# A change to a kernel

A Trainium2 kernel in Tile for eight cores. Each change is traced through the code before it is run; then its result is given, and at the end why.

## The inputs

From the reference program:

~~~python
D_MODEL = 2048
BATCH = 1
SEQ = 512
DEPTH = 1
CHUNK = 64
PLE_DIM = 256
D_MIX = D_MODEL
RET_WIDTH = D_MIX // 2
DIFF_WIDTH = D_MIX - RET_WIDTH
RET_HEADS = 8
RET_DV = RET_WIDTH // RET_HEADS
RET_DK = RET_DV // 2
DIFF_HEADS = 8
DIFF_DV = DIFF_WIDTH // DIFF_HEADS
DIFF_DH = DIFF_DV // 2
Q_BLOCK = 128
ROPE_BASE = 10000.0
EPS = 1e-6
RET_Q_COLS = RET_HEADS * RET_DK
RET_K_COLS = RET_HEADS * RET_DK
RET_V_COLS = RET_WIDTH
RET_G_COLS = RET_WIDTH
DIFF_Q_COLS = DIFF_HEADS * 2 * DIFF_DH
DIFF_K_COLS = DIFF_HEADS * 2 * DIFF_DH
DIFF_V_COLS = DIFF_WIDTH
DIFF_G_COLS = DIFF_WIDTH
D_IN = RET_Q_COLS + RET_K_COLS + RET_V_COLS + RET_G_COLS + DIFF_Q_COLS + DIFF_K_COLS + DIFF_V_COLS + DIFF_G_COLS
kernel_name = 'hybrid_retention_diffattn_layer'
F32 = jnp.float32
_first_inputs = setup_float32
_narrow_inputs = setup_float32
~~~

The reference program's inputs, by name, type and shape, before any split over the cores:

~~~text
x: bfloat16 [1, 512, 2048]
p: bfloat16 [1, 1, 512, 256]
attn_norm: bfloat16 [1, 2048]
w_in: bfloat16 [1, 2048, 7168]
ret_gn: bfloat16 [1, 1024]
diff_qn: bfloat16 [1, 64]
diff_kn: bfloat16 [1, 64]
diff_lq1: bfloat16 [1, 64]
diff_lk1: bfloat16 [1, 64]
diff_lq2: bfloat16 [1, 64]
diff_lk2: bfloat16 [1, 64]
diff_subln: bfloat16 [1, 128]
w_out: bfloat16 [1, 2048, 2048]
ple_norm: bfloat16 [1, 2048]
w_ple_gate: bfloat16 [1, 2048, 2048]
w_ple_proj: bfloat16 [1, 256, 2048]
~~~

## The kernel

This version passes the check below.

~~~python
import math
import numpy as np
import ml_dtypes
import concourse.bass as bass
from concourse import mybir
F32 = mybir.dt.float32
BF = mybir.dt.bfloat16
AF = mybir.ActivationFunctionType
OP = mybir.AluOpType
AX = mybir.AxisListType
P = 128
S = 512
D = 2048
NT = S // P
NK = D // P
EPS = 1e-6
LAM_INIT = 0.8 - 0.6 * math.exp(-0.3 * 0)
NEG = -1.0e30
GROUPS = [list(range(8))]
def input_shard_spec():
    return {}
def _rope_pack():
    selq = np.zeros((128, 128), np.float32)
    rotq = np.zeros((128, 128), np.float32)
    selk = np.zeros((128, 128), np.float32)
    rotk = np.zeros((128, 128), np.float32)
    for a in range(64):
        selq[a, a] = 1.0
        selk[64 + a, a] = 1.0
    for a in range(32):
        rotq[a + 32, a] = -1.0
        rotq[a, a + 32] = 1.0
        rotk[64 + a + 32, a] = -1.0
        rotk[64 + a, a + 32] = 1.0
    inv_freq = 10000.0 ** (-np.arange(32, dtype=np.float64) / 32)
    ang = np.arange(S, dtype=np.float64)[None, :] * inv_freq[:, None]
    cos = np.tile(np.cos(ang), (4, 1)).astype(np.float32)
    sin = np.tile(np.sin(ang), (4, 1)).astype(np.float32)
    pack = np.concatenate([selq, rotq, selk, rotk, cos, sin], axis=1)
    return pack.astype(ml_dtypes.bfloat16)
def _decay_pack():
    out = np.zeros((8, 128, 512), np.float64)
    j = np.arange(128)[:, None]
    i = np.arange(512)[None, :]
    dist = np.abs(i - j)
    keep = (j // 64) <= (i // 64)
    for h in range(8):
        lg = np.log1p(-np.exp2(-5.0 - h))
        out[h] = np.where(keep, np.exp(dist * lg), 0.0) * (64.0 ** -0.5)
    return out.astype(np.float32).astype(ml_dtypes.bfloat16)
I32 = mybir.dt.int32
KAPPA = 2.0 ** -40
SS_MAX = 2.0 ** 48
LAM_MAX = 2.0 ** 52
EXP_MAX = 88.0
def _rsqrt(nc, pool, x, n, tag):
    sh = pool.tile([P, n], I32, name=tag + "s")
    nc.vector.tensor_scalar(sh[:], x.bitcast(I32), 1, None, OP.logical_shift_right)
    y = pool.tile([P, n], F32, name=tag + "y")
    nc.vector.tensor_scalar(y[:].bitcast(I32), sh[:], -1.0, 1597463007.0, OP.mult, OP.add)
    t = pool.tile([P, n], F32, name=tag + "t")
    for _ in range(2):
        nc.vector.tensor_tensor(t[:], x, y[:], OP.mult)
        nc.vector.scalar_tensor_tensor(t[:], t[:], -0.5, y[:], OP.mult, OP.mult)
        nc.vector.scalar_tensor_tensor(y[:], t[:], 1.5, y[:], OP.add, OP.mult)
    return y
class _Fill:
    def __init__(self):
        self.queue = []
        self.done = 0
    def add(self, gen):
        self.queue.append(gen)
    def to(self, cycles):
        while self.done < cycles and self.queue:
            try:
                self.done += next(self.queue[0])
            except StopIteration:
                self.queue.pop(0)
def kernel(tc, ins, outs):
    nc = tc.nc
    out = outs[0][0]
    x = ins["x"][0]
    w_in = ins["w_in"][0]
    w_out = ins["w_out"][0]
    w_g = ins["w_ple_gate"][0]
    w_p = ins["w_ple_proj"][0]
    p_in = ins["p"][0, 0]
    rope_d = nc.inline_tensor(_rope_pack(), name="krope")
    ident_d = nc.inline_tensor(np.eye(128, dtype=np.float32).astype(ml_dtypes.bfloat16), name="kident")
    decay_d = nc.inline_tensor(_decay_pack(), name="kdecay")
    def after(inst, earlier):
        tc.add_manual_dep(inst.ins, earlier.ins.name,
                          mybir.DependencyInfo(mybir.DependencyClass.NoSync, mybir.DependencyReason.DATA),
                          reason="issue order")
        return inst
    from contextlib import ExitStack
    with ExitStack() as es:
        cp = es.enter_context(tc.sbuf_pool(name="const", bufs=1))
        wk = es.enter_context(tc.sbuf_pool(name="work", bufs=2))
        acc = es.enter_context(tc.psum_pool(name="acc", bufs=4))
        scp = es.enter_context(tc.psum_pool(name="scp", bufs=4))
        mall = [cp.tile([P, 8, 2, P], BF, name=f"mall{t}") for t in range(NT)]
        hall = [cp.tile([P, 8, 129], I32, name=f"hall{t}") for t in range(NT)]
        oall = [cp.tile([P, 8, 256], BF, name=f"oall{t}") for t in range(NT)]
        cc = es.enter_context(tc.collective(
            replica_groups=GROUPS, shared_outs=[t_[:] for t_ in (*mall, *hall, *oall)], sems=12))
        ident = cp.tile([P, P], BF, name="ident")
        nc.scalar.dma_start(out=ident[:], in_=ident_d[:, :])
        vecs = cp.tile([22, P], BF, name="vecs")
        nc.scalar.dma_start(out=vecs[0:16, :], in_=ins["attn_norm"][0].rearrange("(k p) -> k p", p=P))
        groups = [(0, 2), (2, 2), (4, 4), (8, 4), (12, 4)]
        xs_t, w1_t = [], []
        for gi, (k0, nk) in enumerate(groups):
            xs_t.append(cp.tile([P, NT, nk * P], BF, name=f"xin{gi}"))
            w1_t.append(cp.tile([P, nk, 3, P], BF, name=f"w1_{gi}"))
        def load_x(gi):
            k0, nk = groups[gi]
            nc.sync.dma_start(
                out=xs_t[gi][:], in_=x[:, k0 * P:(k0 + nk) * P].rearrange("(t p) c -> p t c", p=P))
        load_x(0)
        pid = nc.sync.partition_id()
        gpid = nc.gpsimd.partition_id()
        w_seg = w_in.rearrange("(k p) (s c) -> p k s c", p=P, s=7)
        def load_w1(gi):
            k0, nk = groups[gi]
            for j in range(3):
                nc.sync.dma_start(out=w1_t[gi][:, :, j, :], in_=w_seg[:, k0:k0 + nk, 3 + j, bass.ds(pid * P, P)])
        load_w1(0)
        for gi in range(1, len(groups)):
            load_x(gi)
            load_w1(gi)
        wv = [cp.tile([P, 8, P], BF, name=f"wv{i}") for i in range(2)]
        for i in range(2):
            nc.sync.dma_start(out=wv[i][:], in_=w_seg[:, 8 * i:8 * i + 8, 1, bass.ds(pid * P, P)])
        rope = cp.tile([P, 512 + 1024], BF, name="rope")
        wqk = [cp.tile([P, 8, 2, 64], BF, name=f"wqk{i}") for i in range(2)]
        w_qk = w_in[:, 0:1024].rearrange("(k p) (s c) -> p k s c", p=P, s=2)
        for i in range(2):
            for j in range(2):
                nc.sync.dma_start(out=wqk[i][:, :, j, :], in_=w_qk[:, 8 * i:8 * i + 8, j, bass.ds(pid * 64, 64)])
        nc.sync.dma_start(out=rope[:], in_=rope_d[:, :])
        wgt = [cp.tile([P, 8, 2, P], BF, name=f"wgt{i}") for i in range(2)]
        for i in range(2):
            for j, seg in enumerate((2, 6)):
                nc.sync.dma_start(out=wgt[i][:, :, j, :], in_=w_seg[:, 8 * i:8 * i + 8, seg, bass.ds(pid * P, P)])
        wo = cp.tile([P, 2, 8, 256], BF, name="wo")
        nc.sync.dma_start(
            out=wo[:].rearrange("p a r c -> p (a r) c"),
            in_=w_out.rearrange("(q p) c -> p q c", p=P)[:, :, bass.ds(pid * 256, 256)])
        xcol = cp.tile([P, NT, 256], BF, name="xcol")
        nc.sync.dma_start(
            out=xcol[:], in_=x.rearrange("(t p) c -> p t c", p=P)[:, :, bass.ds(pid * 256, 256)])
        wpj = cp.tile([P, 2, 256], BF, name="wpj")
        nc.sync.dma_start(
            out=wpj[:], in_=w_p.rearrange("(q p) c -> p q c", p=P)[:, :, bass.ds(pid * 256, 256)])
        pin = cp.tile([P, NT, 256], BF, name="pin")
        nc.sync.dma_start(out=pin[:], in_=p_in.rearrange("(t p) c -> p t c", p=P))
        wg = cp.tile([P, NK, 256], BF, name="wg")
        nc.sync.dma_start(
            out=wg[:], in_=w_g.rearrange("(q p) c -> p q c", p=P)[:, :, bass.ds(pid * 256, 256)])
        junkw = cp.tile([P, S], BF, name="junkw")
        nc.vector.memset(junkw[:], 0.0)
        ones2 = cp.tile([P, 2], BF, name="ones2")
        nc.gpsimd.memset(ones2[:], 0.0)
        nc.gpsimd.memset(ones2[0:64, 0:1], 1.0)
        nc.gpsimd.memset(ones2[64:128, 1:2], 1.0)
        mlhs = cp.tile([P, P], BF, name="mlhs")
        nc.gpsimd.memset(mlhs[:], 0.0)
        nc.gpsimd.memset(mlhs[0:1, 0:64], 1.0)
        mrhs = cp.tile([P, 64], BF, name="mrhs")
        nc.gpsimd.memset(mrhs[:], 0.0)
        nc.gpsimd.memset(mrhs[0:1, :], NEG)
        qz = [cp.tile([P, S], BF, name=f"qz{c}") for c in range(2)]
        nc.gpsimd.memset(qz[0][64:128, :], 0.0)
        nc.gpsimd.memset(qz[1][0:64, :], 0.0)
        nc.gpsimd.dma_start(out=vecs[16:17, :], in_=ins["ret_gn"][:, bass.ds(gpid * P, P)])
        nc.gpsimd.dma_start(out=vecs[17:18, :], in_=ins["diff_subln"][:, :])
        nc.gpsimd.dma_start(
            out=vecs[18:20, :], in_=ins["ple_norm"][0, bass.ds(gpid * 256, 256)].rearrange("(k p) -> k p", p=P))
        for c in range(2):
            nc.gpsimd.dma_start(out=vecs[20:21, c * 64:(c + 1) * 64], in_=ins["diff_qn"][:, :])
            nc.gpsimd.dma_start(out=vecs[21:22, c * 64:(c + 1) * 64], in_=ins["diff_kn"][:, :])
        lq = cp.tile([P, 4, 64], BF, name="lq")
        for n, key in enumerate(["diff_lq1", "diff_lq2", "diff_lk1", "diff_lk2"]):
            nc.gpsimd.dma_start(out=lq[:, n, :], in_=ins[key][0:1, :].broadcast_to([P, 64]))
        selq = rope[:, 0:128]
        rotq = rope[:, 128:256]
        selk = rope[:, 256:384]
        rotk = rope[:, 384:512]
        cosT = rope[:, 512:1024]
        sinT = rope[:, 1024:1536]
        decay = cp.tile([P, 512], BF, name="decay")
        nc.gpsimd.dma_start(out=decay[:], in_=decay_d[bass.ds(gpid, 1), :, :].rearrange("a p c -> p (a c)"))
        warm = acc.tile([P, S], F32, name="acc")
        for _ in range(6):
            nc.tensor.matmul(warm[:], junkw[:, 0:P], junkw[:], start=True, stop=True)
        gcol = cp.tile([P, 22], F32, name="gcol")
        gps = scp.tile([P, 16], BF, name="sc")
        nc.tensor.transpose(gps[:], vecs[0:16, :], ident[0:16, 0:16])
        nc.vector.tensor_copy(gcol[:, 0:16], gps[:])
        ssp = cp.tile([P, NT, len(groups)], F32, name="ssp")
        xT = [cp.tile([P, S], BF, name=f"xT{k}") for k in range(NK)]
        a_q = acc.tile([P, S], F32, name="acc")
        a_kv = [acc.tile([P, 2, 2, P], F32, name="acc") for _ in range(2)]
        where = {k0 + kk: (gi, kk) for gi, (k0, nk) in enumerate(groups) for kk in range(nk)}
        def transpose_x(k):
            gi, kk = where[k]
            ps = scp.tile([P, S], BF, name="sc")
            for t in range(NT):
                nc.tensor.transpose(ps[:, t * P:(t + 1) * P], xs_t[gi][:, t, kk * P:(kk + 1) * P], ident[:])
            if k % 4 == 3:
                nc.scalar.activation(xT[k][:], ps[:], AF.Copy, scale=gcol[:, k:k + 1])
            else:
                nc.vector.tensor_scalar(xT[k][:], ps[:], gcol[:, k:k + 1], None, OP.mult)
            if kk == groups[gi][1] - 1:
                for t in range(NT):
                    junk = wk.tile([P, 512], BF, name="junk")
                    nc.scalar.activation(junk[:, 0:groups[gi][1] * P], xs_t[gi][:, t, :], AF.Square,
                                         accum_out=ssp[:, t, gi:gi + 1])
        def project1(k):
            gi, kk = where[k]
            w = w1_t[gi]
            nc.tensor.matmul(a_q[:], w[:, kk, 0, :], xT[k][:], start=(k == 0), stop=(k == NK - 1))
            for t in range(NT):
                nc.tensor.matmul(a_kv[t // 2][:, t % 2, :, :].rearrange("p a c -> p (a c)"),
                                 xT[k][:, t * P:(t + 1) * P],
                                 w[:, kk, 1:3, :].rearrange("p a c -> p (a c)"),
                                 start=(k == 0 and t % 2 == 0), stop=(k == NK - 1 and t % 2 == 1))
        transpose_x(0)
        transpose_x(1)
        for k in range(NK):
            if k + 2 < NK:
                transpose_x(k + 2)
            project1(k)
        gps2 = scp.tile([P, 22], BF, name="sc")
        nc.tensor.transpose(gps2[:], vecs[0:22, :], ident[0:22, 0:22])
        nc.vector.tensor_copy(gcol[:, 16:20], gps2[:, 16:20])
        nc.vector.tensor_scalar(gcol[:, 20:21], gps2[:, 20:21], 64.0 ** -0.5, None, OP.mult)
        nc.vector.tensor_copy(gcol[:, 21:22], gps2[:, 21:22])
        vtok = cp.tile([P, NT], F32, name="vtok")
        nc.vector.reduce_sum(vtok[:], ssp[:], AX.X)
        nc.vector.tensor_scalar(vtok[:], vtok[:], 1.0 / D, EPS, OP.mult, OP.add)
        rs = cp.tile([P, NT], F32, name="rs")
        nc.scalar.activation(rs[:], vtok[:], AF.Sqrt)
        nc.vector.reciprocal(rs[:], rs[:])
        rs2 = cp.tile([P, NT], F32, name="rs2")
        nc.vector.tensor_tensor(rs2[:], rs[:], rs[:], OP.mult)
        rsh = cp.tile([P, NT], F32, name="rsh")
        nc.vector.tensor_scalar(rsh[:], rs[:], 0.5, None, OP.mult)
        epsv = cp.tile([P, NT], F32, name="epsv")
        nc.vector.tensor_scalar(epsv[:], vtok[:], EPS, None, OP.mult)
        epsv64 = cp.tile([P, NT, 2], F32, name="epsv64")
        for c in range(2):
            nc.vector.tensor_scalar(epsv64[:, :, c], vtok[:], 64 * EPS, None, OP.mult)
        fill = _Fill()
        a_rv = acc.tile([P, NT, P], F32, name="acc")
        rv = cp.tile([P, NT, P], BF, name="rv")
        def proj_rv():
            for k in range(NK):
                for t in range(NT):
                    nc.tensor.matmul(a_rv[:, t, :], xT[k][:, t * P:(t + 1) * P], wv[k // 8][:, k % 8, :],
                                     start=(k == 0 and t == 0), stop=(k == NK - 1 and t == NT - 1))
                yield 512
            for t in range(NT):
                nc.scalar.activation(rv[:, t, :], a_rv[:, t, :], AF.Copy, scale=rs2[:, t:t + 1])
            yield 0
        rA = cp.tile([P, S], BF, name="rA")
        rB = cp.tile([P, S], BF, name="rB")
        def proj_rqk():
            a_r = acc.tile([P, S], F32, name="acc")
            for k in range(NK):
                nc.tensor.matmul(a_r[:], wqk[k // 8][:, k % 8, :, :].rearrange("p a c -> p (a c)"), xT[k][:],
                                 start=(k == 0), stop=(k == NK - 1))
                yield 512
            nc.vector.tensor_tensor(rA[:], a_r[:], cosT, OP.mult)
            nc.vector.tensor_tensor(rB[:], a_r[:], sinT, OP.mult)
            yield 0
        u = [cp.tile([P, 2, P], BF, name=f"u{t}") for t in range(NT)]
        def proj_g(t):
            ag = acc.tile([P, 2, P], F32, name="acc")
            for k in range(NK):
                nc.tensor.matmul(ag[:].rearrange("p a c -> p (a c)"), xT[k][:, t * P:(t + 1) * P],
                                 wgt[k // 8][:, k % 8, :, :].rearrange("p a c -> p (a c)"),
                                 start=(k == 0), stop=(k == NK - 1))
                yield 256
            th = wk.tile([P, 2, P], BF, name="th")
            nc.scalar.activation(th[:], ag[:], AF.Tanh, scale=rsh[:, t:t + 1])
            nc.vector.scalar_tensor_tensor(u[t][:], th[:], 1.0, ag[:], OP.add, OP.mult)
            yield 0
        fill.add(proj_rv())
        fill.add(proj_rqk())
        for t in range(NT):
            fill.add(proj_g(t))
        dv = cp.tile([P, NT, P], BF, name="dv")
        kn = cp.tile([P, S], BF, name="kn")
        ksq = cp.tile([P, NT, 2, 64], F32, name="ksq")
        kss = cp.tile([P, NT, 2], F32, name="kss")
        kr = cp.tile([P, NT, 2], F32, name="kr")
        kt = cp.tile([P, NT, 2, 64], BF, name="kt")
        for hf in range(2):
            nc.scalar.activation(ksq[:, 2 * hf:2 * hf + 2, :, :].rearrange("p t a c -> p t (a c)"),
                                 a_kv[hf][:, :, 0, :], AF.Square)
        nc.vector.reduce_sum(kss[:], ksq[:], AX.X)
        nc.vector.tensor_tensor(kss[:], kss[:], epsv64[:], OP.add)
        nc.scalar.activation(kr[:], kss[:], AF.Sqrt, scale=1.0 / 64)
        nc.vector.reciprocal(kr[:], kr[:])
        for hf in range(2):
            sl = slice(2 * hf, 2 * hf + 2)
            last_kt = nc.vector.tensor_tensor(
                kt[:, sl, :, :], a_kv[hf][:, :, 0, :].rearrange("p t (a c) -> p t a c", a=2),
                kr[:, sl, :].unsqueeze(3).broadcast_to([P, 2, 2, 64]), OP.mult)
        qsq = cp.tile([P, S], BF, name="qsq")
        nc.scalar.activation(qsq[:], a_q[:], AF.Square)
        for c in range(2):
            r = slice(64 * c, 64 * c + 64)
            if c == 0:
                nc.vector.tensor_scalar(qz[c][r, :], a_q[r, :], gcol[r, 20:21], None, OP.mult)
            else:
                nc.scalar.activation(qz[c][r, :], a_q[r, :], AF.Copy, scale=gcol[r, 20:21])
        for t in range(NT):
            nc.scalar.activation(dv[:, t, :], a_kv[t // 2][:, t % 2, 1, :], AF.Copy, scale=rs[:, t:t + 1])
        fill.to(4000)
        qps = scp.tile([P, NT, 2], F32, name="sc")
        for t in range(NT):
            nc.tensor.matmul(qps[:, t, :], qsq[:, t * P:(t + 1) * P], ones2[:], start=True, stop=True)
        qss = cp.tile([P, NT, 2], F32, name="qss")
        nc.vector.tensor_tensor(qss[:], qps[:], epsv64[:], OP.add)
        qr = cp.tile([P, NT, 2], F32, name="qr")
        last_sqrt = nc.scalar.activation(qr[:], qss[:], AF.Sqrt, scale=1.0 / 64)
        nc.vector.reciprocal(qr[:], qr[:])
        lm = cp.tile([P, 2, 64], F32, name="lm")
        after(nc.vector.tensor_tensor(lm[:], lq[:, 0:2, :], lq[:, 2:4, :], OP.mult), last_kt)
        ls = cp.tile([P, 2], F32, name="ls")
        nc.vector.reduce_sum(ls[:], lm[:], AX.X)
        nc.vector.tensor_scalar(ls[:], ls[:], EXP_MAX, None, OP.min)
        le = cp.tile([P, 2], F32, name="le")
        after(nc.scalar.activation(le[:], ls[:], AF.Exp), last_sqrt)
        lamc = cp.tile([P, 2], F32, name="lamc")
        nc.gpsimd.memset(lamc[:, 0:1], KAPPA)
        nc.vector.scalar_tensor_tensor(lamc[:, 1:2], le[:, 1:2], -LAM_INIT, le[:, 0:1], OP.add, OP.subtract)
        nc.vector.tensor_scalar(lamc[:, 1:2], lamc[:, 1:2], KAPPA, LAM_MAX, OP.mult, OP.min)
        nc.vector.tensor_scalar(lamc[:, 1:2], lamc[:, 1:2], -LAM_MAX, None, OP.max)
        fill.to(5000)
        kps = scp.tile([P, S], BF, name="sc")
        for t in range(NT):
            nc.tensor.transpose(kps[:, t * P:(t + 1) * P], kt[:, t, :, :].rearrange("p a c -> p (a c)"), ident[:])
        nc.scalar.activation(kn[:], kps[:], AF.Copy, scale=gcol[:, 21:22])
        raw = [cp.tile([P, 2, P], BF, name=f"raw{t}") for t in range(NT)]
        ssm = [cp.tile([P, 2], F32, name=f"ssm{t}") for t in range(NT)]
        state = {}
        def scores(t):
            nk = (t + 1) * P
            scs = []
            mx = wk.tile([P, 2], F32, name="mx")
            l2 = wk.tile([P, 2], F32, name="l2")
            for c in range(2):
                sc = scp.tile([P, S], F32, name="sc")
                nc.tensor.matmul(sc[:, 0:nk], qz[c][:, t * P:(t + 1) * P], kn[:, 0:nk], start=True, stop=False)
                nc.tensor.matmul(sc[:, nk - 64:nk], mlhs[:], mrhs[:], start=False, stop=True)
                nc.vector.reduce_max(mx[:, c:c + 1], sc[:, 0:nk], AX.X)
                scs.append(sc)
            ngm = wk.tile([P, 2], F32, name="ngm")
            nc.vector.scalar_tensor_tensor(ngm[:], mx[:], -1.0, qr[:, t, :], OP.mult, OP.mult)
            e2 = []
            for c in range(2):
                e = wk.tile([P, S], BF, name=f"e{c}")
                nc.scalar.activation(e[:, 0:nk], scs[c][:, 0:nk], AF.Exp, bias=ngm[:, c:c + 1],
                                     scale=qr[:, t, c:c + 1], accum_out=l2[:, c:c + 1])
                e2.append(e)
            r2 = wk.tile([P, 2], F32, name="r2")
            nc.vector.reciprocal(r2[:], l2[:])
            nc.vector.tensor_tensor(r2[:], r2[:], lamc[:], OP.mult)
            a1 = wk.tile([P, S], BF, name="a1")
            nc.vector.tensor_scalar(a1[:, 0:nk], e2[1][:, 0:nk], r2[:, 1:2], None, OP.mult)
            a0 = wk.tile([P, S], BF, name="a0")
            nc.vector.scalar_tensor_tensor(a0[:, 0:nk], e2[0][:, 0:nk], r2[:, 0:1], a1[:, 0:nk], OP.mult, OP.add)
            state[t] = a0
        def attn_T(t):
            nk = (t + 1) * P
            at = scp.tile([P, S], BF, name="sc")
            for kb in range(t + 1):
                nc.tensor.transpose(at[:, kb * P:(kb + 1) * P], state[t][:, kb * P:(kb + 1) * P], ident[:])
            ats = wk.tile([P, S], BF, name="ats")
            if t % 2:
                nc.scalar.copy(ats[:, 0:nk], at[:, 0:nk])
            else:
                nc.vector.tensor_copy(ats[:, 0:nk], at[:, 0:nk])
            state[t] = ats
        def attn_pv(t):
            do = scp.tile([P, P], F32, name="sc")
            for kb in range(t + 1):
                nc.tensor.matmul(do[:], state[t][:, kb * P:(kb + 1) * P], dv[:, kb, :], start=(kb == 0), stop=(kb == t))
            j2 = wk.tile([P, P], F32, name="j2")
            nc.scalar.activation(j2[:], do[:], AF.Square, accum_out=ssm[t][:, 1:2])
            nc.vector.tensor_copy(raw[t][:, 1, :], do[:])
        qk_r = [cp.tile([P, S], BF, name=nm) for nm in ("rq", "rk")]
        def rotate(i):
            sel, rot = ((selq, rotq), (selk, rotk))[i]
            ps = scp.tile([P, S], F32, name="sc")
            nc.tensor.matmul(ps[:], sel, rA[:], start=True, stop=False)
            nc.tensor.matmul(ps[:], rot, rB[:], start=False, stop=True)
            nc.scalar.copy(qk_r[i][:], ps[:])
        pts = [cp.tile([P, S - b * P], BF, name=f"pt{b}") for b in range(NT)]
        def ret_scores(b):
            n = S - b * P
            ps = scp.tile([P, S], F32, name="sc")
            nc.tensor.matmul(ps[:, 0:n], qk_r[1][:, b * P:(b + 1) * P], qk_r[0][:, b * P:S], start=True, stop=True)
            nc.vector.tensor_tensor(pts[b][:], ps[:, 0:n], decay[:, 0:n], OP.mult)
        def ret_pv(t):
            ro = scp.tile([P, P], F32, name="sc")
            for b in range(t + 1):
                nc.tensor.matmul(ro[:], pts[b][:, (t - b) * P:(t - b + 1) * P], rv[:, b, :],
                                 start=(b == 0), stop=(b == t))
            j2 = wk.tile([P, P], F32, name="j2")
            nc.scalar.activation(j2[:], ro[:], AF.Square, accum_out=ssm[t][:, 0:1])
            nc.vector.tensor_copy(raw[t][:, 0, :], ro[:])
        mm = [cp.tile([P, 2, P], BF, name=f"mm{t}") for t in range(NT)]
        def norms(t):
            vs = wk.tile([P, 2], F32, name="vs")
            nc.vector.scalar_tensor_tensor(vs[:, 0:1], ssm[t][:, 0:1], 1.0 / P, epsv[:, t:t + 1], OP.mult, OP.add)
            nc.vector.tensor_scalar(vs[:, 1:2], ssm[t][:, 1:2], 1.0 / P, EPS * KAPPA * KAPPA, OP.mult, OP.add)
            fin = wk.tile([P, 2], F32, name="fin")
            nc.vector.memset(fin[:, 0:1], 1.0)
            nc.vector.tensor_scalar(fin[:, 1:2], ssm[t][:, 1:2], SS_MAX, 1.0 - LAM_INIT, OP.is_lt, OP.mult)
            nc.vector.tensor_scalar(fin[:], fin[:], rsh[:, t:t + 1], None, OP.mult)
            fn = _rsqrt(nc, wk, vs[:], 2, "fn")
            nc.vector.tensor_tensor(fn[:], fn[:], fin[:], OP.mult)
            for a in range(2):
                nc.vector.scalar_tensor_tensor(mm[t][:, a, :], raw[t][:, a, :], fn[:, a:a + 1],
                                               u[t][:, a, :], OP.mult, OP.mult)
        def send_m(t):
            mp = scp.tile([P, 2, P], BF, name="sc")
            for a in range(2):
                nc.tensor.transpose(mp[:, a, :], mm[t][:, a, :], ident[:])
            ms = cp.tile([P, 2, P], BF, name=f"ms{t}")
            nc.vector.tensor_scalar(ms[:, 0, :], mp[:, 0, :], gcol[:, 16:17], None, OP.mult)
            nc.scalar.activation(ms[:, 1, :], mp[:, 1, :], AF.Copy, scale=gcol[:, 17:18])
            cc.remote_dma_broadcast_einops(
                mall[t][:].rearrange("p r a c -> p r (a c)"), ms[:].rearrange("p a c -> p (a c)"),
                remote_sem=cc.sems[t], repeat="R p f -> S p R f")
            cc.wait_inc(cc.sems[t], 16, acquire=[mall[t][:]])
        pT = cp.tile([P, 2, S], BF, name="pT")
        pp = cp.tile([P, NT, 256], F32, name="pp")
        def p_T():
            for a in range(2):
                ps = scp.tile([P, S], BF, name="sc")
                for t in range(NT):
                    nc.tensor.transpose(ps[:, t * P:(t + 1) * P], pin[:, t, a * P:(a + 1) * P], ident[:])
                nc.scalar.copy(pT[:, a, :], ps[:])
        def p_proj(t):
            ps = scp.tile([P, 256], F32, name="sc")
            for a in range(2):
                nc.tensor.matmul(ps[:], pT[:, a, t * P:(t + 1) * P], wpj[:, a, :], start=(a == 0), stop=(a == 1))
            nc.scalar.activation(pp[:, t, :], ps[:], AF.Copy, scale=0.5)
        hb = cp.tile([P, NT, 256], BF, name="hb")
        hs = [cp.tile([P, 129], I32, name=f"hs{t}") for t in range(NT)]
        def proj_out(t):
            hp = acc.tile([P, 256], F32, name="acc")
            for a in range(2):
                for r in range(8):
                    nc.tensor.matmul(hp[:], mall[t][:, r, a, :], wo[:, a, r, :],
                                     start=(a == 0 and r == 0), stop=(a == 1 and r == 7))
            nc.vector.tensor_tensor(hb[:, t, :], hp[:], xcol[:, t, :], OP.add)
            j3 = wk.tile([P, 256], F32, name="j3")
            nc.scalar.activation(j3[:], hb[:, t, :], AF.Square, accum_out=hs[t][:, 128:129].bitcast(F32))
        def send_h(t):
            hx = scp.tile([P, 2, P], BF, name="sc")
            for ct in range(2):
                nc.tensor.transpose(hx[:, ct, :], hb[:, t, ct * P:(ct + 1) * P], ident[:])
            nc.vector.tensor_scalar(hs[t][:, 0:64].bitcast(BF), hx[:, 0, :], gcol[:, 18:19], None, OP.mult)
            nc.scalar.activation(hs[t][:, 64:128].bitcast(BF), hx[:, 1, :], AF.Copy, scale=gcol[:, 19:20])
            cc.remote_dma_broadcast_einops(hall[t][:], hs[t][:], remote_sem=cc.sems[4 + t], repeat="R p f -> S p R f")
            cc.wait_inc(cc.sems[4 + t], 16, acquire=[hall[t][:]])
        def gate(t):
            gp = acc.tile([P, 256], F32, name="acc")
            for r in range(8):
                for ct in range(2):
                    nc.tensor.matmul(gp[:], hall[t][:, r, ct * 64:(ct + 1) * 64].bitcast(BF), wg[:, r * 2 + ct, :],
                                     start=(r == 0 and ct == 0), stop=(r == 7 and ct == 1))
            hss = wk.tile([P, 1], F32, name="hss")
            nc.vector.reduce_sum(hss[:], hall[t][:, :, 128:129].bitcast(F32).rearrange("p r a -> p (r a)"), AX.X)
            nc.vector.tensor_scalar(hss[:], hss[:], 1.0 / D, EPS, OP.mult, OP.add)
            rh = _rsqrt(nc, wk, hss[:], 1, "rh")
            nc.vector.tensor_scalar(rh[:], rh[:], 0.5, None, OP.mult)
            th = wk.tile([P, 256], BF, name="tg")
            nc.scalar.activation(th[:], gp[:], AF.Tanh, scale=rh[:])
            o1 = wk.tile([P, 256], F32, name="o1")
            nc.vector.scalar_tensor_tensor(o1[:], th[:], 1.0, pp[:, t, :], OP.add, OP.mult)
            ob = cp.tile([P, 256], BF, name=f"ob{t}")
            nc.vector.tensor_tensor(ob[:], o1[:], hb[:, t, :], OP.add)
            cc.remote_dma_broadcast_einops(oall[t][:], ob[:], remote_sem=cc.sems[8 + t], repeat="R p f -> S p R f")
            cc.wait_inc(cc.sems[8 + t], 16, acquire=[oall[t][:]])
            nc.sync.dma_start(out=out[t * P:(t + 1) * P, :], in_=oall[t][:].rearrange("p r c -> p (r c)"))
        steps = [
            (6500, scores, 0), (7500, scores, 1), (10000, attn_T, 0), (11000, attn_pv, 0), (11000, scores, 2),
            (13000, attn_T, 1), (14000, attn_pv, 1), (14500, scores, 3), (16000, attn_T, 2), (17200, rotate, 0),
            (17200, attn_pv, 2), (17700, rotate, 1), (19000, attn_T, 3), (19500, ret_scores, 0), (19800, ret_scores, 1),
            (20500, attn_pv, 3), (20500, ret_scores, 2), (20800, ret_scores, 3), (21500, ret_pv, 0), (21800, ret_pv, 1),
            (22300, ret_pv, 2), (22600, ret_pv, 3), (22600, norms, 0), (24400, send_m, 0), (24600, norms, 1), (26000, send_m, 1),
            (28700, norms, 2), (29800, send_m, 2), (30000, proj_out, 0), (32000, send_h, 0),
        ]
        for at, fn_, t in steps:
            fill.to(at)
            fn_(t)
        fill.to(1 << 30)
        norms(3)
        p_T()
        send_m(3)
        for t in range(NT):
            p_proj(t)
        proj_out(1)
        proj_out(2)
        send_h(1)
        proj_out(3)
        send_h(2)
        gate(0)
        send_h(3)
        for t in range(1, NT):
            gate(t)
~~~

## The check

Each version is built for the chip and then run in the instruction-level simulator with its race detector on. The run must end, and the outputs must be finite and agree with the reference within bounds. A version can fail by a data race, a semaphore race, a deadlock, NaN or inf, wrong values, a read of memory that it has not written, or a refusal by the build. The simulator fills memory that was never written with NaN and refuses most reads of bytes that still belong to an earlier tile. Tile gives a tile its slot at its first write; tiles of one tag take their slots in the order in which the code first writes them, while other ready work may be reordered; a deadlock over slots is found when the kernel is built.

## Change 1, to the kernel above

~~~diff
--- before.py
+++ after.py
@@ -96,7 +96,7 @@
     from contextlib import ExitStack
     with ExitStack() as es:
         cp = es.enter_context(tc.sbuf_pool(name="const", bufs=1))
-        wk = es.enter_context(tc.sbuf_pool(name="work", bufs=2))
+        wk = es.enter_context(tc.sbuf_pool(name="work", bufs=3))
         acc = es.enter_context(tc.psum_pool(name="acc", bufs=4))
         scp = es.enter_context(tc.psum_pool(name="scp", bufs=4))
         mall = [cp.tile([P, 8, 2, P], BF, name=f"mall{t}") for t in range(NT)]
@@ -118,20 +118,23 @@
             nc.sync.dma_start(
                 out=xs_t[gi][:], in_=x[:, k0 * P:(k0 + nk) * P].rearrange("(t p) c -> p t c", p=P))
         load_x(0)
+        load_x(1)
         pid = nc.sync.partition_id()
         gpid = nc.gpsimd.partition_id()
         w_seg = w_in.rearrange("(k p) (s c) -> p k s c", p=P, s=7)
         def load_w1(gi):
             k0, nk = groups[gi]
+            if nk == 2:
+                for kk in range(nk):
+                    nc.sync.dma_start(out=w1_t[gi][:, kk, :, :], in_=w_seg[:, k0 + kk, 3:6, bass.ds(pid * P, P)])
+                return
             for j in range(3):
                 nc.sync.dma_start(out=w1_t[gi][:, :, j, :], in_=w_seg[:, k0:k0 + nk, 3 + j, bass.ds(pid * P, P)])
         load_w1(0)
-        for gi in range(1, len(groups)):
+        load_w1(1)
+        for gi in range(2, len(groups)):
             load_x(gi)
             load_w1(gi)
-        wv = [cp.tile([P, 8, P], BF, name=f"wv{i}") for i in range(2)]
-        for i in range(2):
-            nc.sync.dma_start(out=wv[i][:], in_=w_seg[:, 8 * i:8 * i + 8, 1, bass.ds(pid * P, P)])
         rope = cp.tile([P, 512 + 1024], BF, name="rope")
         wqk = [cp.tile([P, 8, 2, 64], BF, name=f"wqk{i}") for i in range(2)]
         w_qk = w_in[:, 0:1024].rearrange("(k p) (s c) -> p k s c", p=P, s=2)
@@ -139,6 +142,9 @@
             for j in range(2):
                 nc.sync.dma_start(out=wqk[i][:, :, j, :], in_=w_qk[:, 8 * i:8 * i + 8, j, bass.ds(pid * 64, 64)])
         nc.sync.dma_start(out=rope[:], in_=rope_d[:, :])
+        wv = [cp.tile([P, 8, P], BF, name=f"wv{i}") for i in range(2)]
+        for i in range(2):
+            nc.sync.dma_start(out=wv[i][:], in_=w_seg[:, 8 * i:8 * i + 8, 1, bass.ds(pid * P, P)])
         wgt = [cp.tile([P, 8, 2, P], BF, name=f"wgt{i}") for i in range(2)]
         for i in range(2):
             for j, seg in enumerate((2, 6)):
@@ -272,8 +278,10 @@
                 nc.tensor.matmul(a_r[:], wqk[k // 8][:, k % 8, :, :].rearrange("p a c -> p (a c)"), xT[k][:],
                                  start=(k == 0), stop=(k == NK - 1))
                 yield 512
-            nc.vector.tensor_tensor(rA[:], a_r[:], cosT, OP.mult)
-            nc.vector.tensor_tensor(rB[:], a_r[:], sinT, OP.mult)
+            z = cp.tile([P, S], BF, name="z")
+            nc.scalar.copy(z[:], a_r[:])
+            nc.vector.tensor_tensor(rA[:], z[:], cosT, OP.mult)
+            nc.gpsimd.tensor_tensor(rB[:], z[:], sinT, OP.mult)
             yield 0
         u = [cp.tile([P, 2, P], BF, name=f"u{t}") for t in range(NT)]
         def proj_g(t):
@@ -287,8 +295,8 @@
             nc.scalar.activation(th[:], ag[:], AF.Tanh, scale=rsh[:, t:t + 1])
             nc.vector.scalar_tensor_tensor(u[t][:], th[:], 1.0, ag[:], OP.add, OP.mult)
             yield 0
+        fill.add(proj_rqk())
         fill.add(proj_rv())
-        fill.add(proj_rqk())
         for t in range(NT):
             fill.add(proj_g(t))
         dv = cp.tile([P, NT, P], BF, name="dv")
@@ -317,9 +325,7 @@
                 nc.vector.tensor_scalar(qz[c][r, :], a_q[r, :], gcol[r, 20:21], None, OP.mult)
             else:
                 nc.scalar.activation(qz[c][r, :], a_q[r, :], AF.Copy, scale=gcol[r, 20:21])
-        for t in range(NT):
-            nc.scalar.activation(dv[:, t, :], a_kv[t // 2][:, t % 2, 1, :], AF.Copy, scale=rs[:, t:t + 1])
-        fill.to(4000)
+        fill.to(1000)
         qps = scp.tile([P, NT, 2], F32, name="sc")
         for t in range(NT):
             nc.tensor.matmul(qps[:, t, :], qsq[:, t * P:(t + 1) * P], ones2[:], start=True, stop=True)
@@ -328,25 +334,29 @@
         qr = cp.tile([P, NT, 2], F32, name="qr")
         last_sqrt = nc.scalar.activation(qr[:], qss[:], AF.Sqrt, scale=1.0 / 64)
         nc.vector.reciprocal(qr[:], qr[:])
+        tab = cp.tile([P, 1], F32, name="tab")
+        table = after(nc.scalar.activation(tab[:], ones2[:, 0:1], AF.Exp), last_sqrt)
         lm = cp.tile([P, 2, 64], F32, name="lm")
         after(nc.vector.tensor_tensor(lm[:], lq[:, 0:2, :], lq[:, 2:4, :], OP.mult), last_kt)
         ls = cp.tile([P, 2], F32, name="ls")
         nc.vector.reduce_sum(ls[:], lm[:], AX.X)
         nc.vector.tensor_scalar(ls[:], ls[:], EXP_MAX, None, OP.min)
         le = cp.tile([P, 2], F32, name="le")
-        after(nc.scalar.activation(le[:], ls[:], AF.Exp), last_sqrt)
+        after(nc.scalar.activation(le[:], ls[:], AF.Exp), table)
         lamc = cp.tile([P, 2], F32, name="lamc")
         nc.gpsimd.memset(lamc[:, 0:1], KAPPA)
         nc.vector.scalar_tensor_tensor(lamc[:, 1:2], le[:, 1:2], -LAM_INIT, le[:, 0:1], OP.add, OP.subtract)
         nc.vector.tensor_scalar(lamc[:, 1:2], lamc[:, 1:2], KAPPA, LAM_MAX, OP.mult, OP.min)
         nc.vector.tensor_scalar(lamc[:, 1:2], lamc[:, 1:2], -LAM_MAX, None, OP.max)
-        fill.to(5000)
+        fill.to(1500)
         kps = scp.tile([P, S], BF, name="sc")
         for t in range(NT):
             nc.tensor.transpose(kps[:, t * P:(t + 1) * P], kt[:, t, :, :].rearrange("p a c -> p (a c)"), ident[:])
-        nc.scalar.activation(kn[:], kps[:], AF.Copy, scale=gcol[:, 21:22])
+        kn_i = after(nc.scalar.activation(kn[:], kps[:], AF.Copy, scale=gcol[:, 21:22]), table)
+        for t in range(NT):
+            after(nc.scalar.activation(dv[:, t, :], a_kv[t // 2][:, t % 2, 1, :], AF.Copy, scale=rs[:, t:t + 1]), kn_i)
         raw = [cp.tile([P, 2, P], BF, name=f"raw{t}") for t in range(NT)]
-        ssm = [cp.tile([P, 2], F32, name=f"ssm{t}") for t in range(NT)]
+        ssm = cp.tile([P, 2, NT], F32, name="ssm")
         state = {}
         def scores(t):
             nk = (t + 1) * P
@@ -371,7 +381,7 @@
             nc.vector.reciprocal(r2[:], l2[:])
             nc.vector.tensor_tensor(r2[:], r2[:], lamc[:], OP.mult)
             a1 = wk.tile([P, S], BF, name="a1")
-            nc.vector.tensor_scalar(a1[:, 0:nk], e2[1][:, 0:nk], r2[:, 1:2], None, OP.mult)
+            nc.gpsimd.tensor_scalar(a1[:, 0:nk], e2[1][:, 0:nk], r2[:, 1:2], None, OP.mult)
             a0 = wk.tile([P, S], BF, name="a0")
             nc.vector.scalar_tensor_tensor(a0[:, 0:nk], e2[0][:, 0:nk], r2[:, 0:1], a1[:, 0:nk], OP.mult, OP.add)
             state[t] = a0
@@ -391,8 +401,8 @@
             for kb in range(t + 1):
                 nc.tensor.matmul(do[:], state[t][:, kb * P:(kb + 1) * P], dv[:, kb, :], start=(kb == 0), stop=(kb == t))
             j2 = wk.tile([P, P], F32, name="j2")
-            nc.scalar.activation(j2[:], do[:], AF.Square, accum_out=ssm[t][:, 1:2])
-            nc.vector.tensor_copy(raw[t][:, 1, :], do[:])
+            nc.scalar.copy(raw[t][:, 1, :], do[:])
+            nc.scalar.activation(j2[:], raw[t][:, 1, :], AF.Square, accum_out=ssm[:, 1, t:t + 1])
         qk_r = [cp.tile([P, S], BF, name=nm) for nm in ("rq", "rk")]
         def rotate(i):
             sel, rot = ((selq, rotq), (selk, rotk))[i]
@@ -412,23 +422,28 @@
                 nc.tensor.matmul(ro[:], pts[b][:, (t - b) * P:(t - b + 1) * P], rv[:, b, :],
                                  start=(b == 0), stop=(b == t))
             j2 = wk.tile([P, P], F32, name="j2")
-            nc.scalar.activation(j2[:], ro[:], AF.Square, accum_out=ssm[t][:, 0:1])
-            nc.vector.tensor_copy(raw[t][:, 0, :], ro[:])
+            nc.scalar.copy(raw[t][:, 0, :], ro[:])
+            nc.scalar.activation(j2[:], raw[t][:, 0, :], AF.Square, accum_out=ssm[:, 0, t:t + 1])
         mm = [cp.tile([P, 2, P], BF, name=f"mm{t}") for t in range(NT)]
-        def norms(t):
-            vs = wk.tile([P, 2], F32, name="vs")
-            nc.vector.scalar_tensor_tensor(vs[:, 0:1], ssm[t][:, 0:1], 1.0 / P, epsv[:, t:t + 1], OP.mult, OP.add)
-            nc.vector.tensor_scalar(vs[:, 1:2], ssm[t][:, 1:2], 1.0 / P, EPS * KAPPA * KAPPA, OP.mult, OP.add)
-            fin = wk.tile([P, 2], F32, name="fin")
-            nc.vector.memset(fin[:, 0:1], 1.0)
-            nc.vector.tensor_scalar(fin[:, 1:2], ssm[t][:, 1:2], SS_MAX, 1.0 - LAM_INIT, OP.is_lt, OP.mult)
-            nc.vector.tensor_scalar(fin[:], fin[:], rsh[:, t:t + 1], None, OP.mult)
-            fn = _rsqrt(nc, wk, vs[:], 2, "fn")
-            nc.vector.tensor_tensor(fn[:], fn[:], fin[:], OP.mult)
+        vs = cp.tile([P, 2, NT], F32, name="vs")
+        fin = cp.tile([P, 2, NT], F32, name="fin")
+        state["fn"] = None
+        def norms(_):
+            nc.vector.scalar_tensor_tensor(vs[:, 0, :], ssm[:, 0, :], 1.0 / P, epsv[:], OP.mult, OP.add)
+            nc.vector.tensor_scalar(vs[:, 1, :], ssm[:, 1, :], 1.0 / P, EPS * KAPPA * KAPPA, OP.mult, OP.add)
+            fn = _rsqrt(nc, cp, vs[:].rearrange("p a t -> p (a t)"), 2 * NT, "fn")
+            nc.gpsimd.tensor_copy(fin[:, 0, :], rsh[:])
+            nc.gpsimd.tensor_scalar(fin[:, 1, :], ssm[:, 1, :], SS_MAX, 1.0 - LAM_INIT, OP.is_lt, OP.mult)
+            nc.gpsimd.tensor_tensor(fin[:, 1, :], fin[:, 1, :], rsh[:], OP.mult)
+            nc.vector.tensor_tensor(fn[:], fn[:], fin[:].rearrange("p a t -> p (a t)"), OP.mult)
+            state["fn"] = fn
+        def mult(t):
             for a in range(2):
-                nc.vector.scalar_tensor_tensor(mm[t][:, a, :], raw[t][:, a, :], fn[:, a:a + 1],
-                                               u[t][:, a, :], OP.mult, OP.mult)
+                (nc.vector, nc.vector)[a].scalar_tensor_tensor(
+                    mm[t][:, a, :], raw[t][:, a, :], state["fn"][:, a * NT + t:a * NT + t + 1],
+                    u[t][:, a, :], OP.mult, OP.mult)
         def send_m(t):
+            mult(t)
             mp = scp.tile([P, 2, P], BF, name="sc")
             for a in range(2):
                 nc.tensor.transpose(mp[:, a, :], mm[t][:, a, :], ident[:])
@@ -492,28 +507,18 @@
             cc.wait_inc(cc.sems[8 + t], 16, acquire=[oall[t][:]])
             nc.sync.dma_start(out=out[t * P:(t + 1) * P, :], in_=oall[t][:].rearrange("p r c -> p (r c)"))
         steps = [
-            (6500, scores, 0), (7500, scores, 1), (10000, attn_T, 0), (11000, attn_pv, 0), (11000, scores, 2),
-            (13000, attn_T, 1), (14000, attn_pv, 1), (14500, scores, 3), (16000, attn_T, 2), (17200, rotate, 0),
-            (17200, attn_pv, 2), (17700, rotate, 1), (19000, attn_T, 3), (19500, ret_scores, 0), (19800, ret_scores, 1),
-            (20500, attn_pv, 3), (20500, ret_scores, 2), (20800, ret_scores, 3), (21500, ret_pv, 0), (21800, ret_pv, 1),
-            (22300, ret_pv, 2), (22600, ret_pv, 3), (22600, norms, 0), (24400, send_m, 0), (24600, norms, 1), (26000, send_m, 1),
-            (28700, norms, 2), (29800, send_m, 2), (30000, proj_out, 0), (32000, send_h, 0),
+            (1500, scores, 0), (2000, scores, 1), (2500, attn_T, 0), (2500, attn_pv, 0), (3000, scores, 2),
+            (3500, attn_T, 1), (3500, attn_pv, 1), (4500, scores, 3), (5500, attn_T, 2), (5500, attn_pv, 2),
+            (8192, rotate, 0), (8192, rotate, 1), (8192, attn_T, 3), (8192, attn_pv, 3), (8700, ret_scores, 0),
+            (8700, ret_scores, 1), (9200, ret_scores, 2), (9200, ret_scores, 3),
+            (16400, ret_pv, 0), (16400, ret_pv, 1), (16400, ret_pv, 2), (16400, ret_pv, 3), (16400, norms, 0),
+            (20500, send_m, 0), (24600, send_m, 1), (28700, send_m, 2), (28700, proj_out, 0),
+            (28700, send_h, 0), (1 << 30, send_m, 3), (0, proj_out, 1), (0, send_h, 1), (0, proj_out, 2), (0, send_h, 2),
+            (0, gate, 0), (0, proj_out, 3), (0, send_h, 3), (0, gate, 1), (0, gate, 2), (0, gate, 3),
         ]
+        fill_p = lambda: [p_T(), *[p_proj(t) for t in range(NT)]]
         for at, fn_, t in steps:
             fill.to(at)
+            if fn_ is gate and t == 0:
+                fill_p()
             fn_(t)
-        fill.to(1 << 30)
-        norms(3)
-        p_T()
-        send_m(3)
-        for t in range(NT):
-            p_proj(t)
-        proj_out(1)
-        proj_out(2)
-        send_h(1)
-        proj_out(3)
-        send_h(2)
-        gate(0)
-        send_h(3)
-        for t in range(1, NT):
-            gate(t)
~~~

### Trace

1. The diff, in order.
- `wk` goes from `bufs=2` to 3.
- `load_x(1)` moves up. Groups 0 and 1 load `w1_t` per `kk` in `[P, 3, P]` pieces. The `wv` loads move after `rope`.
- `proj_rqk` drains `a_r` to a new `z`, then writes `rA` on Vector and `rB` on GpSimd.
- `proj_rqk` is queued before `proj_rv`.
- The `dv` copies move after `kn_i`; `fill.to(4000)` becomes 1000 and `fill.to(5000)` becomes 1500; `tab`/`table` is added.
- `ssm` becomes one `[P, 2, NT]` tile.
- `a1` moves to GpSimd. `attn_pv` and `ret_pv` copy to `raw`, then square `raw`.
- `norms` runs once for all tokens, with `vs` and `fin` in `cp`; `mult(t)` runs inside `send_m`.
- `steps` has new numbers and takes over the old tail; `fill_p` runs before `gate(0)`.

2. Space. The `wk` tags total 9728 bytes of large tiles (junk 1024, th 512, e0, e1, a0, a1 and ats 5120, j2 512, j3 1024, tg 512, o1 1024) plus eight small tiles at 32 bytes, which makes 9984. Three slots are 29952. The `cp` tiles:
- mall, hall, oall 49280
- ident, vecs 512
- xin, w1 28672
- rope through wg 40960
- junkw through decay 5024
- gcol, ssp, xT 16576
- token vectors 192
- rv, rA, rB, z, u 6144
- dv through qsq 6208
- qss through lamc 704
- raw, ssm, qk_r, pts, mm 8736
- vs, fin, fn 160
- ms, pT, pp, hb, hs, ob 14464

That is 177632. Together they make 207584 bytes, against about 212992 usable by the Trainium skill's SBUF page. It fits by about 5200 bytes.

3. Loads. For `gi=0, kk=0` the target `w1_t[0][:, 0, :, :]` is `[P, 3, P]`, and the source `w_seg[:, 0, 3:6, ds]` has the same shape. For `gi=1, kk=1` the source row is k=3. Segments 3, 4, 5 match the old `3 + j`. Both 2-wide groups are fully written; groups 2 to 4 take the old path. `wv` is still loaded above its first read in `proj_rv`.

4. Fill counter, run by hand. `to` loops `while self.done < cycles and self.queue`, and the queue head is now `proj_rqk`. Each of its sixteen K trips yields 512; the drain to `z`, `rA` and `rB` stands after the loop and runs only on the 17th `next`.
- `fill.to(1000)`: 512, 1024.
- `fill.to(1500)`: 1536, three trips.
- Steps 1500, 2000, 2500, 3000, 3500, 4500, 5500 leave 1536, 2048, 2560, 3072, 3584, 4608, 5632. That is 11 trips.
- Step 8192: 6144, 6656, 7168, 7680, 8192. That is the 16th trip.

5. Question: does `fill.to(8192)` also run the drain? At 8192 the test `8192 < 8192` is false and the loop ends. The generator is suspended at the `yield 512` of k=15. `nc.scalar.copy(z[:], a_r[:])` and both multiplies have not been issued.

6. The next call is `rotate(0)`, which issues `nc.tensor.matmul(ps[:], sel, rA[:], ...)` and then `rB[:]`. The only writers of `rA` and `rB` are the two multiplies in `proj_rqk`. The following three steps, `rotate(1)`, `attn_T(3)` and `attn_pv(3)`, also carry 8192, so nothing advances. Only `fill.to(8700)` before `ret_scores(0)` takes the 17th `next`. The reads therefore precede the writes in program order, and dependency tracking gives them no producer: these are reads of tiles with no bytes written and no slot. The before version used 17200 against 16384, so its drain had run.

7. The other thresholds. `ret_pv` at 16400 lies above 16384, so `rv` is drained. 20500, 24600 and 28700 lie above 20480, 24576 and 28672, so `u[0]` to `u[2]` exist before their `send_m`. `1 << 30` empties the queue before `send_m(3)`. Only 8192 is an exact tie.

8. `acc` slots. Write order is warm 0, a_q 1, a_kv 2 and 3, a_r 0, a_rv 1, ag0 2, ag1 3, ag2 0, ag3 1, hp0 2. In this order `ag0` takes the slot of `a_kv[0]`, whose last readers are the `dv` copies for t=0 and 1 behind `kn_i`. `kn_i` needs `kps`, whose transposes are issued before any `ag0` matmul. At 28700 the counter stops at 28928 with ag3 open in slot 1, and hp0 takes slot 2, freed by `u[0]`. No cycle appears.

9. Operands. GpSimd reads `z`, `sinT`, `e2[1]`, `r2`, `ssm`, `rsh` and `fin`, all in SBUF, so its lack of a PSUM port, stated by the Trainium skill's PSUM page, is respected. `z` is bf16 where `a_r` was fp32, which is one more rounding before a product that was already stored in bf16.

10. Norms. At `norms` all four `attn_pv` and `ret_pv` have written `ssm[:, 1, t]` and `ssm[:, 0, t]`. `vs` flattens to 8 columns, and index `a * NT + t` runs 0 to 7, matching `fin`. `state["fn"]` is set before the first `mult`. `fill_p` writes `pp` before `gate(0)` reads it. `tab` reads `ones2[:, 0:1]`, set by three memsets.

11. Weighing. The read of `rA` and `rB` in `rotate` before any write is fixed by integers in the code and is met on every schedule. Nothing else found fails. The forecast is a failure by a read of memory never written, most likely at the first matmul of `rotate(0)`. If the read were let through it would bring NaN, but the refusal comes first.

Verdict before the run: it reads memory that it has not written, or goes out of bounds (chance of passing: 3 in 100).

### Result

The version read memory that it had not written, or went out of bounds.

~~~text
concourse.bass_interp.WorkerFailure: Worker process crashed during simulation: 1 (exit code 1), 2 (exit code 1), 3 (exit code 1), 4 (exit code 1), 5 (exit code 1), 6 (exit code 1), 7 (exit code 1), 8 (exit code 1)
Worker 1 raised RuntimeError: Attempt to read data for sbuf tensor rA_484 (id: 95) accessed memory that's uninitialized
(The other workers' errors are in this exception's `raised`, and on stderr.)
~~~

## Trying a fix

Steps 5 and 6 found this. The message's rA_484 is the tile `rA` that `rotate(0)` reads; the sixteenth 512 ends `fill.to(8192)` exactly at its bound. The repair needs a threshold above 8192 so that the drain is issued first. Step 7's other thresholds hold.

~~~diff
--- before.py
+++ after.py
@@ -510,5 +510,5 @@
             (1500, scores, 0), (2000, scores, 1), (2500, attn_T, 0), (2500, attn_pv, 0), (3000, scores, 2),
             (3500, attn_T, 1), (3500, attn_pv, 1), (4500, scores, 3), (5500, attn_T, 2), (5500, attn_pv, 2),
-            (8192, rotate, 0), (8192, rotate, 1), (8192, attn_T, 3), (8192, attn_pv, 3), (8700, ret_scores, 0),
+            (8200, rotate, 0), (8200, rotate, 1), (8200, attn_T, 3), (8200, attn_pv, 3), (8700, ret_scores, 0),
             (8700, ret_scores, 1), (9200, ret_scores, 2), (9200, ret_scores, 3),
             (16400, ret_pv, 0), (16400, ret_pv, 1), (16400, ret_pv, 2), (16400, ret_pv, 3), (16400, norms, 0),
~~~

At 8192 the loop now takes the seventeenth `next`, which issues `z`, `rA` and `rB`, then removes the generator and runs one trip of `proj_rv` to 8704. The three following steps and 8700 add nothing, 9200 gives 9216, and 16384 is reached as before. The first write of `a_rv` only moves before `rotate(0)`, into the slot of the already read `a_q`. No space changes. A fault later in the simulation, hidden until now, is the main remaining risk. Chance of passing: 88 in 100.

The patched version passed the check.

The run confirms that, with `(8200, rotate, 0)`, the kernel passes the whole check; it was not run on a chip. The patch cures the fault: the writes of `rA` and `rB` are now issued before `rotate` reads them. It gives up no part of the change, and only puts the first `proj_rv` trip ahead of `rotate(0)`. Issuing the drain in `proj_rqk` before its last `yield 512` would be another place to mend, not tried.

## Why change 1 failed

The deciding rule is in the code: `to` loops only while `self.done < cycles`, so a threshold equal to the yielded total leaves the tail after the generator's loop unrun. The refusal itself comes from the message.

In the kernel before the change, `rotate` stood at 17200, above the 16384 that `proj_rv` and `proj_rqk` yield together, and so both were drained.

A chip would be harmed (not run): by the code's own order, `rq` and `rk` are computed from bytes that are not the projection.

The trace in hindsight. The forecast of the failure was right, and steps 4 to 6 decided it. The counts recompute, as does step 2's 177632 + 29952 = 207584, with about 5200 bytes left. The message names no instruction, so the run does not show that the first matmul of `rotate(0)` was the one refused, though it is the likely one.

One slip, without effect: step 10 says `ones2[:, 0:1]` is "set by three memsets". Two write that column, the full clear and `ones2[0:64, 0:1]`; the third writes column 1.

The patched version keeps everything outside the four changed thresholds, so it settles under this check the doubts closed in steps 2, 3, 8, 9 and 10: space, split loads, `acc` slots, GpSimd operands and the merged norms. Step 11's "it would bring NaN" was not run.

To carry over. When work is issued by a generator driven to a cycle count, and its order or thresholds change, check that the largest threshold run up to each consumer, its own included, lies strictly above the total yielded before the producer's tail. If that largest threshold is equal or lower, the final writes are still unissued when the consumer is issued.
